# A change to a kernel

A Trainium2 kernel in Tile. Each change is traced through the code before it is run; then its result is given, and at the end why.

## The inputs

From the reference program:

~~~python
D_MODEL = 1024
BATCH = 1
SEQ = 1024
DEPTH = 1
DEC_BATCH = 8
DEC_SEQ = 1
PAST_LEN = 8192
PAGE_SIZE = 128
A_HEADS = 4
A_DK = 128
A_DV = 128
A_KWIDTH = A_HEADS * A_DK
A_WIDTH = A_HEADS * A_DV
CONV_WIDTH = 4
CONV_CH = 2 * A_KWIDTH + A_WIDTH
DELTA_CHUNK = 64
B_GROUPS = 4
B_WIDTH = D_MODEL // 2
B_CHUNK = 128
MEM_LEN = 256
C_HEADS = 4
C_DH = 128
C_WIDTH = C_HEADS * C_DH
N_BRANCH = 3
EPS = 1e-6
SPLIT_SIZES = (A_KWIDTH, A_KWIDTH, A_WIDTH, A_HEADS, A_HEADS, A_WIDTH,
               B_WIDTH, B_WIDTH, B_WIDTH, C_WIDTH, C_WIDTH, N_BRANCH * D_MODEL)
IN_COLS = sum(SPLIT_SIZES)
kernel_name = "hybrid_delta_chunkmlp_memxattn_step"
_first_inputs = setup_inputs
_narrow_inputs = setup_inputs
~~~

## The kernel

This version passes the check below. Parts that the changes do not touch are left out, as marked.

~~~python
from contextlib import ExitStack
import numpy as np
import concourse.bass as bass
import concourse.bacc as bacc
import concourse.tile as tile
from concourse import mybir
from concourse._compat import with_exitstack
from concourse.bass_utils import run_bass_kernel_spmd
from concourse.masks import make_identity
F32 = mybir.dt.float32
F32R = mybir.dt.float32r
I32 = mybir.dt.int32
AF = mybir.ActivationFunctionType
ALU = mybir.AluOpType
AX = mybir.AxisListType
PSUM = bass.MemoryType.PSUM
DRAM = bass.MemoryType.DRAM
P = 128
D = 1024
T = 1024
NB = 8
NT = T + NB
KT = D // P
NW = 344
NS = 3
H = 4
CC = 8
MEM = 256
EPS = 1e-6
DKS = 128 ** -0.5
NEG = -1.0e30
PARTS = [slice(0, 256), slice(256, 512), slice(512, 768), slice(768, NT)]
O_Q, O_K, O_V, O_AB, O_AG = 0, 512, 1024, 1536, 1544
O_BU, O_BV, O_BG, O_CQ, O_CG, O_MG = 2056, 2568, 3080, 3592, 4104, 4616
_INS = [
# ... lines 36 to 59 left out
_OUTS = [
# ... lines 61 to 70 left out
def lay_in(inputs):
    a = {n: np.asarray(v) for n, v in inputs.items()}
    def by_part(v):
        return v.reshape(-1, P).T
    out = dict(a)
    x = np.concatenate([a["x_prompt"].reshape(T, D), a["x_sample"].reshape(NB, D)])
    x = x.T.reshape(KT, P, NT).transpose(1, 0, 2)
    out["x_t"] = np.concatenate([x[:, :, s].reshape(P, -1) for s in PARTS], axis=1)
    w = a["w_in"].reshape(D, 7688)
    def tiles(w):
        return w.reshape(-1, P, w.shape[1] // P, P).transpose(2, 1, 0, 3).reshape(w.shape[1] // P, P, -1)
    kv = a["w_mem_kv"].reshape(D, D)
    v = kv[:, 512:].reshape(4, 2, P, 512).transpose(0, 2, 1, 3).reshape(4, P, -1)
    out["w_tiles"] = np.concatenate([tiles(w[:, :O_AB]), tiles(w[:, O_AG:]), tiles(kv[:, :512]), v])
    out["w_ab"] = w[:, O_AB:O_AG].reshape(KT, P, 8).transpose(1, 0, 2)
    out["w_br"] = np.stack([tiles(a[n].reshape(512, D)) for n in ("w_br_a", "w_br_b", "w_br_c")])
    out["mem_t"] = a["mem_prompt"].reshape(MEM, D).T.reshape(KT, P, MEM).transpose(1, 0, 2)
    out["cols"] = np.concatenate(
        [by_part(a[n]) for n in ("norm_g", "mem_norm_g", "b_gate", "conv_w", "a_norm_g")], axis=1
    )
    out["conv_old"] = a["state_conv"].reshape(24, 12, P).transpose(2, 1, 0)
    out["w_spatial_t"] = a["w_spatial"].reshape(H, P, P).transpose(2, 0, 1)
    return {n: np.ascontiguousarray(out[n].reshape(shape)) for n, shape in _INS}
def lay_out(r):
    new = r["conv_new"].T
    return (
# ... lines 97 to 102 left out
        r["sd_sample"].reshape(1, NB, H, P, P),
        np.concatenate([r["conv_kept"], new[3:, None]], axis=1).reshape(1, NB, 3, 1536),
        r["cv_sample"].reshape(1, NB, 1, 512),
    )
class Streams:
    def __init__(self):
        self.items = []
    def add(self, gen):
        self.items.append([gen, 0])
    def tick(self):
        for it in list(self.items):
            if it[1] > 0:
                it[1] -= 1
                continue
            try:
                it[1] = next(it[0]) or 0
            except StopIteration:
                self.items.remove(it)
    def until(self, cond):
        while not cond():
            assert self.items
            self.tick()
@with_exitstack
def tile_mixer_step(ctx: ExitStack, tc: tile.TileContext, a):
    nc = tc.nc
    V, S, G, PE, SP = nc.vector, nc.scalar, nc.gpsimd, nc.tensor, nc.sync
    ctx.enter_context(tc.manual_schedule())
    run = Streams()
    tick = run.tick
    done = set()
    def pool(name, bufs=1, **kw):
        return tc.tile_pool(name=name, bufs=bufs, **kw)
    def scoped(st, name, bufs=1, side="left"):
        return st.enter_context(pool(name, bufs, side=side, reuse_waits="tile"))
    const = ctx.enter_context(pool("const"))
    hst = ExitStack()
    big = scoped(hst, "big", side="right")
    wp = ctx.enter_context(pool("wp", 2))
    sm = ctx.enter_context(pool("sm", 2))
    dr = ctx.enter_context(pool("dr", 1, space=DRAM))
    ps = ctx.enter_context(pool("ps", 1, space=PSUM))
    def pj():
        return ps.tile([P, 512], F32, tag="pj", name="pj", bufs=2)
    def tp():
        return ps.tile([P, 512], F32, tag="tp", name="tp", bufs=2)
    def dl():
        return ps.tile([P, 512], F32, tag="dl", name="dl", bufs=4)
    def f32(ap):
        return ap.bitcast(F32)
    def split(hi, lo, src):
        S.copy(out=hi, in_=src)
        V.tensor_tensor(out=lo, in0=src, in1=f32(hi), op=ALU.subtract)
    def rsqrt_ops(out, x, tag):
        t = sm.tile([P, x.shape[1]], F32, tag=tag + "_t", name="rs_t")[: x.shape[0]]
        yield V.tensor_scalar(
            out=out.bitcast(I32), in0=x.bitcast(I32), scalar1=-0.5,
            scalar2=float(0x5F3759DF), op0=ALU.mult, op1=ALU.add,
        )
        for _ in range(3):
            yield V.tensor_tensor(out=t, in0=out, in1=out, op=ALU.mult)
            yield V.scalar_tensor_tensor(out=t, in0=t, scalar=0.5, in1=x, op0=ALU.mult, op1=ALU.mult)
            yield V.scalar_tensor_tensor(
                out=out, in0=t, scalar=1.5, in1=out, op0=ALU.subtract, op1=ALU.mult, reverse0=True
            )
    def rsqrt(out, x, tag):
        for _ in rsqrt_ops(out, x, tag):
            pass
    def rsqrt_slow(out, x, tag, per=4):
        for i, _ in enumerate(rsqrt_ops(out, x, tag)):
            if i % per == per - 1:
                yield
    ident = const.tile([P, P], F32, name="ident")
    make_identity(nc, ident)
    ones = const.tile([P, P], F32, name="ones")
    G.memset(ones, 1.0)
    colv = const.tile([P, 89], F32, name="colv")
    c_mn, c_bg, c_cw, c_an = 8, 16, 40, 88
    hTh = big.tile([P, KT, NT], F32R, name="hTh")
    hTl = big.tile([P, KT, NT], F32R, name="hTl")
    def transpose(out, in_):
        p = in_.shape[0]
        PE.transpose(out, in_, ident[:p, :p])
    gate_col = [(br, f) for br in (0, 2, 1) for f in range(KT)]
    n_gate = [1]
    def gates(n):
        n_gate[0] += n
        return [("gate", i) for i in range(n_gate[0] - n, n_gate[0])]
# ... lines 190 to 205 left out
    def w_of(kind, i):
        if kind == "br":
            br, f = gate_col[i]
            return a["w_br"][br, f], H
        if kind == "gate":
            br, f = gate_col[i]
            return a["w_tiles"][36 + br * KT + f], KT
        return a["w_tiles"][tile0[kind] + i], KT
    order = [(k, i) + w_of(k, i) for k, i in sum(plan_a, []) + plan_c + plan_m]
    raws, splits, w_pos = {}, {}, [0]
    def w_load(i, eng=None):
        if i < len(order) and i not in raws:
            nk = order[i][3]
            raws[i] = wp.tile([P, KT, P], F32, tag="raw", name="raw", bufs=4)[:, :nk]
            (eng or S).dma_start(out=raws[i].rearrange("p k n -> p (k n)"), in_=order[i][2])
    def w_split(i, slow=True, eng=V, pool=wp):
        if i < len(order) and i not in splits:
            nk = order[i][3]
            hi = pool.tile([P, KT, P], F32R, tag="whi", name="whi")[:, :nk]
            lo = pool.tile([P, KT, P], F32R, tag="wlo", name="wlo")[:, :nk]
            splits[i] = (hi, lo)
            S.copy(out=hi, in_=raws[i])
            if slow:
                yield
            eng.tensor_tensor(out=lo, in0=raws[i], in1=f32(hi), op=ALU.subtract)
    def w_next(*key, now=False):
        i = w_pos[0]
        w_pos[0] += 1
        assert order[i][:2] == key
        w_load(i + 2)
        w_load(i + 3)
        for _ in w_split(i, slow=False):
            pass
        def ahead():
            if not now:
                yield
            yield from w_split(i + 1)
        run.add(ahead())
        return splits.pop(i)
    def mm3(out, wh, wl, rh, rl, nk, ticks=True):
        ops = [(w(k), r(k)) for w, r in ((wh, rh), (wh, rl), (wl, rh)) for k in range(nk)]
        for i, (w, r) in enumerate(ops):
            PE.matmul(out, lhsT=w, rhs=r, start=(i == 0), stop=(i == len(ops) - 1))
            if ticks and i % 6 == 5:
                tick()
    def h_group(w, n, sl=None):
        sl = sl or slice(n * NW, (n + 1) * NW)
        o = pj()[:, :sl.stop - sl.start]
        mm3(o, lambda k: w[0][:, k], lambda k: w[1][:, k], lambda k: hTh[:, k, sl], lambda k: hTl[:, k, sl], KT)
        return sl, o
    def project(kind, i, evac):
        w = w_next(kind, i)
        for n in range(NS):
            evac(n, *h_group(w, n))
    def spread(np_, rs, tiles):
        t = dl()
        at = 0
        for i, n in tiles:
            dg = np_.tile([P, P], F32, tag="dg", name="dg", bufs=2)[:n, :n]
            V.tensor_scalar(out=dg, in0=ident[:n, :n], scalar1=rs[:n, i:i + 1], scalar2=None, op0=ALU.mult)
            PE.matmul(t[:, at:at + n], lhsT=ones[:n], rhs=dg, start=True, stop=True)
            at += n
        return t[:, :at]
    def scale(x, r, col, k):
        V.scalar_tensor_tensor(
            out=x[:, k], in0=x[:, k], scalar=colv[:, col + k:col + k + 1], in1=r, op0=ALU.mult, op1=ALU.mult
        )
    def mem_norm(np_, srcs, dst_h, dst_l):
        ss = np_.tile([P, 2], F32, tag="nss", name="mss")
        r = np_.tile([P, 2], F32, tag="nrs", name="mrs")
        xt = np_.tile([P, KT, MEM], F32, name="memT", bufs=1)
        xs = []
        for i, src in enumerate(srcs):
            x = np_.tile([P, D], F32, tag="x", name="x")
            SP.dma_start(out=x, in_=src)
            xs.append(x)
        SP.dma_start(out=xt, in_=a["mem_t"])
        yield 6
        for i, x in enumerate(xs):
            S.activation(out=x, in_=x, func=AF.Square, accum_out=ss[:, i:i + 1])
            yield 1
        V.tensor_scalar(out=ss, in0=ss, scalar1=1.0 / D, scalar2=EPS, op0=ALU.mult, op1=ALU.add)
        yield from rsqrt_slow(r, ss, "m", 2)
        t = spread(np_, r, [(0, P), (1, P)])
        yield 1
        for b in range(2):
            ks = slice(b * 4, b * 4 + 4)
            for k in range(b * 4, b * 4 + 4):
                scale(xt, t, c_mn, k)
                if k % 2:
                    yield
            split(dst_h[:, ks], dst_l[:, ks], xt[:, ks])
            yield 1
        done.add("mem")
    warm = const.tile([P, 1], F32, name="warm")
    S.activation(out=warm, in_=ones[:, 0:1], func=AF.Silu)
    nst = ExitStack()
    np_ = scoped(nst, "norm", side="right")
    srcs = [a["x_prompt"][i * P:(i + 1) * P] for i in range(CC)] + [a["x_sample"]]
    rows = [P] * CC + [NB]
    part = PARTS
    in_part = [(0, 1), (2, 3), (4, 5), (6, 7, 8)]
    xT = [np_.tile([P, KT, s.stop - s.start], F32, name=f"xT{n}") for n, s in enumerate(part)]
    xin = {}
    def x_load(*tiles):
        for i in tiles:
            x = xin[i] = np_.tile([P, D], F32, tag="x", name="x", bufs=5)
            SP.dma_start(out=x[:rows[i]], in_=srcs[i])
    def xt_load(n):
        SP.dma_start(
            out=xT[n].rearrange("p k n -> p (k n)"), in_=a["x_t"][:, KT * part[n].start:KT * part[n].stop]
        )
    x_load(0, 1)
    xt_load(0)
    SP.dma_start(out=colv, in_=a["cols"])
    w_load(0, SP)
    x_load(2, 3)
    w_load(1, SP)
    xt_load(1)
    w_load(2, SP)
    x_load(4)
    nss = np_.tile([P, 9], F32, name="nss")
    nrs = np_.tile([P, 9], F32, name="nrs")
    V.memset(nss, 1.0)
    xst = ExitStack()
    xp = scoped(xst, "xp")
    scT = xp.tile([P, 12, 24], F32, name="scT")
    wab = xp.tile([P, KT, 8], F32, name="wab")
    wab2 = xp.tile([P, KT, 16], F32R, name="wab2")
    def n_square(i):
        x = xin[i][:rows[i]]
        S.activation(out=x, in_=x, func=AF.Square, accum_out=nss[:rows[i], i:i + 1])
    def n_newton(n):
        sl = slice(in_part[n][0], in_part[n][-1] + 1)
        x = nss[:, sl]
        V.tensor_scalar(out=x, in0=x, scalar1=1.0 / D, scalar2=EPS, op0=ALU.mult, op1=ALU.add)
        yield from rsqrt_ops(nrs[:, sl], x, f"n{n}")
    def n_split(n, b, eng=V):
        ks = slice(b * 4, b * 4 + 4)
        x, hi, lo = xT[n][:, ks], hTh[:, ks, part[n]], hTl[:, ks, part[n]]
        S.copy(out=hi, in_=x)
        eng.tensor_tensor(out=lo, in0=x, in1=f32(hi), op=ALU.subtract)
    def n_part(n):
        x = xT[n]
        r = spread(np_, nrs, [(i, rows[i]) for i in in_part[n]])
        yield
        for k in range(KT):
            scale(x, r, 0, k)
            if k % 2:
                yield
        n_split(n, 0)
        n_split(n, 1)
        done.add(("norm", n))
    n_square(0)
    n_square(1)
    for _ in n_newton(0):
        pass
    wsp = [w_split(0, eng=G), w_split(1, eng=G)]
    next(wsp[0])
    for _ in n_part(0):
        pass
    next(wsp[0], None)
    next(wsp[1])
    n_square(2)
    n_square(3)
    next(wsp[1], None)
    for _ in w_split(2, slow=False, eng=G, pool=np_):
        pass
    xt_load(2)
    x_load(5, 6)
    xt_load(3)
    x_load(7, 8)
    w_load(3)
    SP.dma_start(out=wab, in_=a["w_ab"])
    SP.dma_start(out=scT, in_=a["conv_old"])
    SP.dma_start(out=a["conv_kept"], in_=a["state_conv"][:, 1:3, :])
    def norm_gen():
        for n in range(1, 4):
            yield
            for i, _ in enumerate(n_newton(n)):
                if i % 4 == 3:
                    yield
            yield from n_part(n)
            if n < 3:
                for i in in_part[n + 1]:
                    n_square(i)
        split(wab2[:, :, 0:8], wab2[:, :, 8:16], wab)
    run.add(norm_gen())
    ya_d, bv_d, ug_d, yc_d, yb_d = (
        [dr.tile([P, NT], F32, name=f"{n}{h}") for h in range(H)] for n in ("ya", "bv", "ug", "yc", "yb")
    )
    gate_d = {}
    def stage():
        return wp.tile([P, NT], F32, tag="stg", name="stg", bufs=3)
    def bc4(x):
        return x.unsqueeze(2).to_broadcast([P, x.shape[1], P])
    dst = ExitStack()
    kq_t, v_t, kq_s = {}, {}, {}
    xraw = {}
    def conv_gen(ti, dstk, raw, key):
        SP.dma_start(out=a["conv_new"][ti * P:(ti + 1) * P], in_=raw[:, T:T + 3 + NB])
        cw = [colv[:, c_cw + j * 12 + ti:c_cw + j * 12 + ti + 1] for j in range(4)]
        d = dstk[:, :T]
        s = scT[:, ti].rearrange("p (b j) -> p j b", j=3)
        e = dstk[:, T:NT]
        if key[0] == "q":
            tmp = xp.tile([P, T], F32, tag="cvt", name="cvt", bufs=1)
            for j in range(4):
                for c in range(0, T, 512):
                    cs = slice(c, c + 512)
                    x = raw[:, j + c:j + c + 512]
                    o = tmp[:, cs] if j else d[:, cs]
                    G.tensor_tensor(out=o, in0=x, in1=cw[j].to_broadcast([P, 512]), op=ALU.mult)
                    if j:
                        G.tensor_tensor(out=d[:, cs], in0=d[:, cs], in1=o, op=ALU.add)
        else:
            V.tensor_scalar(out=d, in0=raw[:, 0:T], scalar1=cw[0], scalar2=None, op0=ALU.mult)
        V.tensor_scalar(out=e, in0=s[:, 0], scalar1=cw[0], scalar2=None, op0=ALU.mult)
        yield
        for j in range(1, 4):
            if key[0] != "q":
                V.scalar_tensor_tensor(out=d, in0=raw[:, j:j + T], scalar=cw[j], in1=d, op0=ALU.mult, op1=ALU.add)
            x = s[:, j] if j < 3 else raw[:, 3 + T:3 + NT]
            V.scalar_tensor_tensor(out=e, in0=x, scalar=cw[j], in1=e, op0=ALU.mult, op1=ALU.add)
            yield 1
        yield 10 if key[0] == "q" else 2
        S.activation(out=dstk, in_=dstk, func=AF.Silu)
        done.add(key)
    def qkv_tile(name, h):
        if name == "k":
            kq_t[h] = xp.tile([P, 2, NT], F32, tag="kq", name="kq")
            v_t[h] = xp.tile([P, NT], F32, tag="vt", name="vt")
        ti, dstk = {
            "k": (4 + h, kq_t[h][:, 0]),
            "v": (8 + h, v_t[h]),
            "q": (h, kq_t[h][:, 1]),
        }[name]
        raw = xp.tile([P, 3 + NT], F32, tag="xraw", name="xraw", bufs=2)
        G.memset(raw[:, 0:3], 0.0)
        def evac(n, sl, o):
            S.copy(out=raw[:, 3 + sl.start:3 + sl.stop], in_=o)
            if n == NS - 1:
                run.add(conv_gen(ti, dstk, raw, (name, h)))
        return evac
    bv0 = stage()
    evacs = [
        qkv_tile("k", 0), qkv_tile("v", 0), lambda n, sl, o: S.copy(out=bv0[:, sl], in_=o),
    ]
    w_pos[0] = 3
    w3 = [splits.pop(i) for i in range(3)]
    for n in range(4):
        run.until(lambda: ("norm", n) in done)
        for i, (w, ev) in enumerate(zip(w3, evacs)):
            ev(NS - 1 if n == 3 else 0, *h_group(w, n, part[n]))
            if n == 3 and i == 0:
                w_load(4)
            if n == 3 and i == 1:
                for _ in w_split(3, slow=False):
                    pass
    SP.dma_start(out=bv_d[0], in_=bv0)
    run.until(lambda: not any(g for g in run.items if g[0].__name__ == "norm_gen"))
    nst.close()
    project("q", 0, qkv_tile("q", 0))
    dp = scoped(dst, "dp")
    mask = dp.tile([P, P], F32, name="mask")
    G.memset(mask, 0.0)
    G.affine_select(
        out=mask, in_=mask, pattern=[[1, P]], compare_op=ALU.is_ge, fill=NEG, base=0, channel_multiplier=-1
    )
    ut = dp.tile([P, P], F32, name="ut")
    G.affine_select(
        out=ut, in_=ones, pattern=[[1, P]], compare_op=ALU.is_ge, fill=0.0, base=0, channel_multiplier=-1
    )
    al_bc = dp.tile([P, 2, H], F32, name="al_bc")
    SP.dma_start(out=al_bc[:, 0], in_=a["a_log"].partition_broadcast(P))
    SP.dma_start(out=al_bc[:, 1], in_=a["dt_bias"].partition_broadcast(P))
    U = dp.tile([P, CC, P], F32, name="U")
    G.memset(U, 0.0)
    TA = dp.tile([64, CC, 64], F32, name="TA")
    G.memset(TA, 0.0)
    ab = dp.tile([16, 9 * P], F32, tag="r", name="ab")
    G.memset(ab[:, NT:], 0.0)
    beta = dp.tile([P, H, 9], F32, name="beta")
    g = dp.tile([P, H, 9], F32, name="g")
    gc = dp.tile([P, H, CC], F32, name="gc")
    eg = dp.tile([P, H, CC], F32, name="eg")
    egl = dp.tile([P, H, CC], F32, name="egl")
    ekd = dp.tile([P, H, CC], F32, name="ekd")
    gcd = dr.tile([32, P], F32, name="gcd")
    bs = dp.tile([P, H, NB], F32, name="bs")
    as_ = dp.tile([P, H, NB], F32, name="as_")
    for n in range(NS):
        sl = slice(n * NW, (n + 1) * NW)
        o = pj()[:16, :NW]
        for k in range(KT):
            PE.matmul(o, lhsT=wab2[:, k], rhs=hTh[:, k, sl], start=(k == 0), stop=False)
            PE.matmul(o, lhsT=wab2[:, k], rhs=hTl[:, k, sl], start=False, stop=(k == KT - 1))
            if k % 3 == 2:
                tick()
        S.copy(out=ab[:, sl], in_=o)
    def gates_gen():
        sel = dp.tile([16, 8], F32, name="sel")
        V.tensor_tensor(out=sel, in0=ident[:16, 0:8], in1=ident[:16, 8:16], op=ALU.add)
        yield
        t = tp()
        for i in range(9):
            PE.matmul(t[:, i * 8:(i + 1) * 8], lhsT=ab[:, i * P:(i + 1) * P], rhs=sel, start=True, stop=True)
        abt = dp.tile([P, 2, H, 9], F32, name="abt")
        V.tensor_copy(out=abt, in_=t[:, :72].rearrange("p (i t h) -> p t h i", i=9, t=2))
        yield
        S.activation(out=beta, in_=abt[:, 0], func=AF.Exp, scale=-1.0)
        z = abt[:, 1]
        V.tensor_tensor(out=z, in0=z, in1=al_bc[:, 1].unsqueeze(2).to_broadcast([P, H, 9]), op=ALU.add)
        e1 = dp.tile([P, H, 9], F32, name="e1")
        V.tensor_scalar(out=e1, in0=z, scalar1=-1.0, scalar2=None, op0=ALU.mult)
        V.tensor_tensor(out=e1, in0=z, in1=e1, op=ALU.min)
        S.activation(out=e1, in_=e1, func=AF.Exp)
        S.activation(out=al_bc[:, 0], in_=al_bc[:, 0], func=AF.Exp)
        yield
        V.tensor_scalar(out=beta, in0=beta, scalar1=1.0, scalar2=None, op0=ALU.add)
        V.reciprocal(out=beta, in_=beta)
        s1 = dp.tile([P, H, 9], F32, name="s1")
        V.tensor_scalar(out=s1, in0=e1, scalar1=2.0, scalar2=None, op0=ALU.add)
        V.reciprocal(out=s1, in_=s1)
        V.tensor_tensor(out=s1, in0=s1, in1=e1, op=ALU.mult)
        s2 = dp.tile([P, H, 9], F32, name="s2")
        V.tensor_tensor(out=s2, in0=s1, in1=s1, op=ALU.mult)
        V.tensor_scalar(out=e1, in0=s2, scalar1=2.0 / 17.0, scalar2=None, op0=ALU.mult)
        yield
        for m in range(15, 1, -2):
# ... lines 536 to 538 left out
        V.scalar_tensor_tensor(out=e1, in0=e1, scalar=2.0, in1=s1, op0=ALU.add, op1=ALU.mult)
        V.scalar_tensor_tensor(out=z, in0=z, scalar=0.0, in1=e1, op0=ALU.max, op1=ALU.add)
# ... lines 541 to 543 left out
        gp = dp.tile([P, H, CC], F32, name="gp")
        V.tensor_copy(out=gp, in_=g[:, :, :CC])
        gpf = gp.rearrange("p h c -> p (h c)")
        yield 3
        t = tp()
        PE.matmul(t[:, 0:32], lhsT=ut, rhs=gpf, start=True, stop=True)
        PE.matmul(t[:, 32:64], lhsT=ones, rhs=gpf, start=True, stop=True)
        PE.matmul(t[:32, 128:256], lhsT=gpf, rhs=ut, start=True, stop=True)
        gcr = dp.tile([32, P], F32, name="gcr")
        S.copy(out=gcr, in_=t[:32, 128:256])
        SP.dma_start(out=gcd, in_=gcr)
        sbg = dr.tile([NB, 2, H], F32, name="sbg")
        SP.dma_start(out=sbg[:, 0], in_=beta[:NB, :, 8])
        SP.dma_start(out=sbg[:, 1], in_=g[:NB, :, 8])
        tg = t[:, 32:64].rearrange("p (h c) -> p h c", h=H)
        V.tensor_copy(out=gc, in_=t[:, 0:32].rearrange("p (h c) -> p h c", h=H))
        V.tensor_tensor(out=ekd, in0=tg, in1=gc, op=ALU.subtract)
        S.activation(out=egl, in_=tg, func=AF.Exp)
        S.activation(out=eg, in_=gc, func=AF.Exp)
        S.activation(out=ekd, in_=ekd, func=AF.Exp)
        sbb = dp.tile([P, NB, 2, H], F32, name="sbb")
        SP.dma_start(out=sbb, in_=sbg.rearrange("b t h -> (b t h)").partition_broadcast(P))
        done.add("gates")
        yield 5
        V.tensor_copy(out=bs, in_=sbb[:, :, 0].rearrange("p b h -> p h b"))
        S.activation(out=as_, in_=sbb[:, :, 1].rearrange("p b h -> p h b"), func=AF.Exp)
        done.add("sgates")
    ag_t = {}
    def sample_gen(h):
        kq, vs = kq_s[h]
        ks, qs = kq[:, 0], kq[:, 1]
        st = dp.tile([P, NB, P], F32, tag="st", name="st")
        SP.dma_start(out=st, in_=a["state_delta"][:, h].rearrange("b k v -> k b v"))
        pr = sm.tile([P, 3, NB], F32, tag="pr", name="pr")
        V.tensor_tensor(out=pr[:, 0], in0=ks, in1=ks, op=ALU.mult)
        V.tensor_tensor(out=pr[:, 1], in0=qs, in1=qs, op=ALU.mult)
        V.tensor_tensor(out=pr[:, 2], in0=ks, in1=qs, op=ALU.mult)
        yield 1
        t = tp()
        PE.matmul(t[:, 0:24], lhsT=ones, rhs=pr.rearrange("p t b -> p (t b)"), start=True, stop=True)
        ssn = sm.tile([P, 24], F32, tag="ssn", name="ssn")
        V.tensor_scalar(out=ssn, in0=t[:, 0:24], scalar1=EPS, scalar2=None, op0=ALU.add)
        kqd = sm.tile([P, NB], F32, tag="kqd", name="kqd")
        V.tensor_copy(out=kqd, in_=t[:, 16:24])
        yield
        rn = sm.tile([P, 16], F32, tag="rn", name="rn")
        yield from rsqrt_slow(rn, ssn[:, 0:16], "ds")
        V.tensor_scalar(out=rn[:, 8:16], in0=rn[:, 8:16], scalar1=DKS, scalar2=None, op0=ALU.mult)
        kqn = sm.tile([P, 2, NB], F32, tag="kqn", name="kqn")
        V.tensor_tensor(out=kqn, in0=kq, in1=rn.rearrange("p (t b) -> p t b", t=2), op=ALU.mult)
        V.tensor_tensor(out=kqd, in0=kqd, in1=rn[:, 0:8], op=ALU.mult)
        V.tensor_tensor(out=kqd, in0=kqd, in1=rn[:, 8:16], op=ALU.mult)
        yield 1
        while "sgates" not in done:
            yield
        r = tp()[:, 0:16].rearrange("p (b t) -> p t b", t=2)
        for b in range(NB):
            PE.matmul(r[:, :, b], lhsT=st[:, b], rhs=kqn[:, :, b], start=True, stop=True)
        d = sm.tile([P, NB], F32, tag="dd", name="dd")
        V.tensor_tensor(out=d, in0=r[:, 0], in1=as_[:, h], op=ALU.mult)
        o = sm.tile([P, NB], F32, tag="do", name="do")
        V.tensor_tensor(out=o, in0=r[:, 1], in1=as_[:, h], op=ALU.mult)
        V.tensor_tensor(out=d, in0=vs, in1=d, op=ALU.subtract)
        V.tensor_tensor(out=d, in0=d, in1=bs[:, h], op=ALU.mult)
        yield
        V.tensor_tensor(out=kqd, in0=kqd, in1=d, op=ALU.mult)
        V.tensor_tensor(out=o, in0=o, in1=kqd, op=ALU.add)
        o2 = sm.tile([P, NB], F32, tag="do2", name="do2")
        V.tensor_tensor(out=o2, in0=o, in1=o, op=ALU.mult)
        yield 1
        t = tp()
        PE.matmul(t[:, 0:8], lhsT=ones, rhs=o2, start=True, stop=True)
        transpose(t[:NB, P:2 * P], d)
        drow = dp.tile([NB, P], F32, tag="drow", name="drow", bufs=2)
        S.copy(out=drow, in_=t[:NB, P:2 * P])
        V.tensor_scalar(out=o2, in0=t[:, 0:8], scalar1=1.0 / P, scalar2=EPS, op0=ALU.mult, op1=ALU.add)
        dd = dr.tile([NB, P], F32, tag="ddr", name="ddr", bufs=4)
        SP.dma_start(out=dd, in_=drow)
        dbc = dp.tile([P, NB, P], F32, tag="dbc", name="dbc")
        SP.dma_start(out=dbc, in_=dd.rearrange("b v -> (b v)").partition_broadcast(P))
        ro = sm.tile([P, NB], F32, tag="dro", name="dro")
        yield
        yield from rsqrt_slow(ro, o2, "do")
        V.tensor_tensor(out=o, in0=o, in1=ro, op=ALU.mult)
        yield
        V.tensor_tensor(out=st, in0=st, in1=bc4(as_[:, h]), op=ALU.mult)
# ... lines 630 to 636 left out
        SP.dma_start(out=a["sd_sample"][:, h].rearrange("b k v -> k b v"), in_=st)
        while ("ag", h) not in done:
            yield
        V.scalar_tensor_tensor(
            out=ag_t[h][:, T:NT], in0=o, scalar=colv[:, c_an:c_an + 1], in1=ag_t[h][:, T:NT], op0=ALU.mult, op1=ALU.mult
        )
        done.add(("sample", h))
    def junk():
        return dp.tile([P, P], F32, tag="junk", name="junk", bufs=2)
    def delta_gen(h):
        while not {("k", h), ("v", h), ("q", h), "gates"} <= done:
            yield
        yield 1
        kq, vt = kq_t[h], v_t[h]
        kqs = sm.tile([P, 2, NB], F32, tag="kqs", name="kqs")
        G.tensor_copy(out=kqs, in_=kq[:, :, T:NT])
        vss = sm.tile([P, NB], F32, tag="vss", name="vss")
        G.tensor_copy(out=vss, in_=vt[:, T:NT])
        kq_s[h] = (kqs, vss)
        gcb = dp.tile([P, CC, P], F32, tag="gcb", name="gcb")
        SP.dma_start(out=gcb, in_=gcd[h * CC:(h + 1) * CC].rearrange("c i -> (c i)").partition_broadcast(P))
        E = dp.tile([P, CC, P], F32, tag="E", name="E")
        ss = sm.tile([P, 2, CC], F32, tag="ss", name="ss")
        Kg = dp.tile([P, CC, P], F32, tag="Kg", name="Kg")
        kd = dp.tile([P, CC, P], F32, tag="kd", name="kd")
        r = dp.tile([P, CC, P], F32, tag="r", name="r")
        ssk = sm.tile([P, CC], F32, tag="ssk", name="ssk")
        cj = sm.tile([P, CC], F32, tag="cj", name="cj")
        ck = sm.tile([P, CC], F32, tag="ck", name="ck")
        nk = sm.tile([P, CC], F32, tag="nk", name="nk")
        halves = [slice(0, 4), slice(4, 8)]
        kt = []
        for cs in halves:
            t = dl().rearrange("p (c n) -> p c n", c=4)
            kt.append(t)
            for c in range(4):
                cc = cs.start + c
                transpose(t[:, c], kq[:, 0, cc * P:(cc + 1) * P])
            for c in range(4):
                cc = cs.start + c
                S.activation(out=junk(), in_=t[:, c], func=AF.Square, accum_out=ss[:, 0, cc:cc + 1])
            V.tensor_tensor(out=Kg[:, cs], in0=t, in1=bc4(eg[:, h, cs]), op=ALU.mult)
            yield 1
        for c in range(CC):
            V.scalar_tensor_tensor(
                out=E[:, c], in0=gcb[:, c], scalar=gc[:, h, c:c + 1], in1=mask, op0=ALU.subtract, op1=ALU.add
            )
            if c % 4 == 3:
                yield
        S.activation(out=E, in_=E, func=AF.Exp)
        S.activation(out=gcb, in_=gcb, func=AF.Exp)
        V.tensor_scalar(out=ssk, in0=ss[:, 0], scalar1=EPS, scalar2=None, op0=ALU.add)
        V.reciprocal(out=cj, in_=ssk)
        V.tensor_tensor(out=cj, in0=cj, in1=beta[:, h, :CC], op=ALU.mult)
        V.tensor_tensor(out=ck, in0=cj, in1=ekd[:, h], op=ALU.mult)
        yield
        LA = dp.tile([P, 2, CC, P], F32, tag="LA", name="LA")
        for c in range(CC):
            t = dl()[:, :256].rearrange("p (t i) -> p t i", t=2)
            sl = slice(c * P, (c + 1) * P)
            PE.matmul(t, lhsT=kq[:, 0, sl], rhs=kq[:, :, sl], start=True, stop=True)
            V.scalar_tensor_tensor(
# ... lines 699 to 701 left out
            if c % 2 == 1:
                yield
        bsl = [slice(32 * b, 32 * b + 32) for b in range(4)]
        b0, b1, b2, b3 = bsl
        ld = dr.tile([CC, 4, 32, 32], F32, tag="ld", name="ld", bufs=2)
        for b in range(4):
            SP.dma_start(out=ld[:, b].rearrange("c j i -> j c i"), in_=LA[bsl[b], 0, :, bsl[b]])
        Lt = dp.tile([P, 32, 32], F32, tag="E", name="Lt")
# ... lines 710 to 712 left out
        X = dp.tile([P, 8, 32], F32, tag="X", name="X")
        G.memset(X, 0.0)
        for q in range(4):
            G.memset(X[bsl[q]].rearrange("p m i -> p (m i)")[:, q:256:36], 1.0)
        for cs, t in zip(halves, kt):
            V.tensor_tensor(out=kd[:, cs], in0=t, in1=bc4(ck[:, cs]), op=ALU.mult)
            yield
        yield from rsqrt_slow(nk, ssk, "nk")
        V.tensor_tensor(out=nk, in0=nk, in1=ssk, op=ALU.mult)
# ... lines 722 to 739 left out
        V.tensor_tensor(out=gcb, in0=qg, in1=gcb, op=ALU.mult)
        yield
        ssq = sm.tile([P, CC], F32, tag="ssq", name="ssq")
        V.tensor_scalar(out=ssq, in0=ss[:, 1], scalar1=EPS, scalar2=None, op0=ALU.add)
        rq = sm.tile([P, CC], F32, tag="rq", name="rq")
        yield from rsqrt_slow(rq, ssq, "rq")
        V.tensor_scalar(out=rq, in0=rq, scalar1=DKS, scalar2=None, op0=ALU.mult)
        yield 2
        for j in range(31):
            m, n = j // 4 + 1, 31 - j
            tm = dp.tile([P, 256], F32, tag="itmp", name="itmp", bufs=2)[:, :m * n].rearrange("p (m n) -> p m n", m=m)
# ... lines 751 to 759 left out
        ud = dr.tile([CC, 4, 8, 4, 32], F32, tag="ud", name="ud", bufs=2)
# ... lines 761 to 766 left out
        T2 = dp.tile([P, CC, 32], F32, tag="T2", name="T2")
        V.transpose(out=TA[b0, :, b0], in_=U[b0, :, b0])
        V.transpose(out=T2[b2], in_=U[b2, :, b2])
        V.transpose(out=TA[b1, :, b1], in_=U[b1, :, b1])
        yield 1
        pn = dp.tile([P, CC, 32], F32, tag="pn", name="pn")
# ... lines 773 to 777 left out
        S.mul(out=pn[b1], in_=t1[b1], mul=-1.0)
        V.tensor_scalar(out=pn[b3], in0=t2[b3], scalar1=-1.0, scalar2=None, op0=ALU.mult)
# ... lines 780 to 786 left out
        V.tensor_copy(out=TA[b1, :, b0], in_=t3[b1, 0])
        S.copy(out=U[b2, :, b3], in_=t4[b2])
        S.copy(out=U[b0, :, b1], in_=t3[b0, 1])
        yield 1
        lo_, hi_ = slice(0, 64), slice(64, 128)
        p2 = dp.tile([P, CC, 64], F32, tag="p2", name="p2")
# ... lines 793 to 795 left out
        S.mul(out=p2[hi_], in_=t1[hi_], mul=-1.0)
# ... lines 797 to 800 left out
        V.tensor_copy(out=U[lo_, :, hi_], in_=t1[lo_])
# ... lines 802 to 810 left out
        sso = sm.tile([P, CC], F32, tag="sso", name="sso")
        Sc = None
        for c in range(CC):
# ... lines 814 to 817 left out
            y = dp.tile([P, P], F32, tag="y", name="y", bufs=2)
# ... lines 819 to 822 left out
            Sn = dp.tile([P, P], F32, tag="S", name="S", bufs=2)
# ... lines 824 to 835 left out
        SP.dma_start(out=a["sd_prompt"][h], in_=Sc)
        ms = sm.tile([P, CC], F32, tag="ms", name="ms")
        V.tensor_tensor(out=ms, in0=rq, in1=rq, op=ALU.mult)
        V.tensor_tensor(out=ms, in0=ms, in1=sso, op=ALU.mult)
        V.tensor_scalar(out=ms, in0=ms, scalar1=1.0 / P, scalar2=EPS, op0=ALU.mult, op1=ALU.add)
        ro = sm.tile([P, CC], F32, tag="ro", name="ro")
        yield from rsqrt_slow(ro, ms, "ro")
        V.tensor_tensor(out=ro, in0=ro, in1=rq, op=ALU.mult)
        V.tensor_tensor(out=o_t, in0=o_t, in1=bc4(ro), op=ALU.mult)
# ... lines 845 to 858 left out
        SP.dma_start(out=ya_d[h], in_=ag_t[h])
        done.add(("delta", h))
    def delta_all():
        yield from gates_gen()
        for h in range(H):
            yield from delta_gen(h)
    def gate_tile(i, t):
        br, f = gate_col[i]
        b = c_bg + br * 8 + f
        project("gate", i, lambda n, sl, o: S.copy(out=t[:, sl], in_=o))
        return dict(out=t, in_=t, func=AF.Sigmoid, bias=colv[:, b:b + 1])
    def gate_spill(i, t, act):
        yield 2
        S.activation(**act)
        gate_d[i] = dr.tile([P, NT], F32, name=f"gate{i}")
        SP.dma_start(out=gate_d[i], in_=t)
    ug_t = {}
    def job(kind, i):
        if kind in ("k", "v", "q"):
            project(kind, i, qkv_tile(kind, i))
        elif kind == "ag":
            t = dp.tile([P, NT], F32, tag="agt", name="agt", bufs=2)
# ... lines 881 to 905 left out
    kTh = kvp.tile([P, H, MEM], F32R, name="kTh")
    kTl = kvp.tile([P, H, MEM], F32R, name="kTl")
    vh = kvp.tile([P, 2, H, P], F32R, name="vh")
    vl = kvp.tile([P, 2, H, P], F32R, name="vl")
    kst = ExitStack()
    mnp = scoped(kst, "memkv", 2, side="right")
    memTh = mnp.tile([P, KT, MEM], F32R, name="memTh", bufs=1)
    memTl = mnp.tile([P, KT, MEM], F32R, name="memTl", bufs=1)
# ... lines 914 to 916 left out
    wsT = bp.tile([P, H, P], F32, name="wsT")
    SP.dma_start(out=wsT, in_=a["w_spatial_t"])
    ws00 = bp.tile([NB, 2, H], F32, name="ws00")
    SP.dma_start(out=ws00[:, 0], in_=a["w_spatial"][:, 0, 0].partition_broadcast(NB))
    SP.dma_start(out=ws00[:, 1], in_=a["b_spatial"][:, 0].partition_broadcast(NB))
    bsp = bp.tile([P, H, P], F32, name="bsp")
    SP.dma_start(out=bsp, in_=a["b_spatial"].rearrange("g t -> (g t)").partition_broadcast(P))
    ln_bc = bp.tile([P, 2, 512], F32, name="ln_bc")
    SP.dma_start(out=ln_bc[:, 0], in_=a["ln_v_g"].partition_broadcast(P))
    SP.dma_start(out=ln_bc[:, 1], in_=a["ln_v_b"].partition_broadcast(P))
# ... lines 927 to 931 left out
    def b_gen():
        yield 14
        vn = []
        def b_load(i):
            n = P if i < 8 else NB
            bt = bp.tile([P, H, P], F32, tag="bt", name="bt", bufs=2)[:, :, :n]
            for g_ in range(H):
                SP.dma_start(out=bt[:, g_], in_=bv_d[g_][:, i * P:i * P + n])
            return bt
        nxt = b_load(0)
        yield 3
        for i in range(9):
# ... lines 944 to 950 left out
            v = bp.tile([P, 512], F32, name=f"vn{i}")[:n]
            S.copy(out=v, in_=t)
            yield 1
            st6 = sm.tile([P, 6], F32, tag="st6", name="st6")[:n]
            V.bn_stats(out=st6, in_=v)
            mv = sm.tile([P, 2], F32, tag="mv", name="mv")[:n]
            V.bn_aggr(out=mv, in_=st6)
            ve = sm.tile([P, 1], F32, tag="ve", name="ve")[:n]
            V.tensor_scalar(out=ve, in0=mv[:, 1:2], scalar1=EPS, scalar2=None, op0=ALU.add)
            yield
            rs = sm.tile([P, 1], F32, tag="lrs", name="lrs")[:n]
# ... lines 962 to 968 left out
        SP.dma_start(out=a["cv_sample"], in_=vn[8])
        sv = bp.tile([P, H, P], F32, tag="bt", name="sv", bufs=2)[:NB]
# ... lines 971 to 974 left out
        V.tensor_tensor(out=sv, in0=sv, in1=ws00[:, 1].unsqueeze(2).to_broadcast([NB, H, P]), op=ALU.add)
        yield
        for g_ in range(H):
            ug = bp.tile([P, NT], F32, tag="ug", name="ug")
# ... lines 979 to 981 left out
            for half in range(2):
# ... lines 983 to 986 left out
                s = bp.tile([P, 512], F32, tag="sp", name="sp")
# ... lines 988 to 1000 left out
    vrow = mnp.tile([P, 2, 512], F32, name="vrow", bufs=1)
    v_ps = []
    def v_gen():
        for m in range(2):
            S.copy(out=vrow[:, m], in_=v_ps[m])
            yield
            split(vh[:, m], vl[:, m], vrow[:, m].rearrange("p (h d) -> p h d", h=H))
            yield
        SP.dma_start(out=a["mv_prompt"].rearrange("(m p) c -> p m c", p=P), in_=vrow)
        done.add("v")
    def kv_job(j):
        run.until(lambda: "mem" in done)
        w = w_next("kv", j, now=True)
        if j < H:
            o = pj()[:, :MEM]
            mm3(o, lambda k: w[0][:, k], lambda k: w[1][:, k], lambda k: memTh[:, k], lambda k: memTl[:, k], KT)
            kv = mnp.tile([P, MEM], F32, tag="kvT", name="kvT")
# ... lines 1018 to 1041 left out
    def sm_max(s, n):
        mx = sm.tile([P, 1], F32, tag="mx", name="mx", bufs=3)[:n]
        V.tensor_reduce(out=mx, in_=s, axis=AX.X, op=ALU.max, negate=True)
        V.tensor_scalar(out=mx, in0=mx, scalar1=DKS, scalar2=None, op0=ALU.mult)
        return mx
    def sm_exp(p, s, mx):
        su = sm.tile([P, 1], F32, tag="sum", name="sum", bufs=3)[: s.shape[0]]
        S.activation(out=p, in_=s, func=AF.Exp, bias=mx, scale=DKS, accum_out=su)
        return su
    def sm_norm(p, su):
        V.reciprocal(out=su, in_=su)
        V.tensor_scalar(out=p, in0=p, scalar1=su, scalar2=None, op0=ALU.mult)
    q_t, y_t = {}, {}
    def cache_load(src, h, hb):
        t = cp.tile([P, 4, 2, P], F32, tag="kv", name="kvt", bufs=3)
        for m in range(2):
            SP.dma_start(
                out=t[:, :, m], in_=src[hb * 4:hb * 4 + 4, m * P:(m + 1) * P, h].rearrange("b p d -> p b d")
            )
        return t
    def csample_gen(h):
# ... lines 1063 to 1069 left out
        qrow = cp.tile([NB, MEM], F32, tag="qp", name="qrow")[:, :P]
        S.copy(out=qrow, in_=t[:NB, :P])
        qd = dr.tile([NB, P], F32, tag="qd", name="qd", bufs=4)
        SP.dma_start(out=qd, in_=qrow)
        qb = cp.tile([P, NB, P], F32, tag="qb", name="qb")
        SP.dma_start(out=qb, in_=qd.rearrange("b v -> (b v)").partition_broadcast(P))
        vts = [cache_load(a["cache_mem_v"], h, 0)]
        yield 6
        sc = sm.tile([P, 2, NB], F32, tag="sc", name="sc")
# ... lines 1079 to 1093 left out
        pb = cp.tile([NB, MEM], F32, tag="qp", name="pb")
# ... lines 1095 to 1101 left out
        pT = cp.tile([P, 2, NB, 32], F32, tag="pTs", name="pTs")
        G.memset(pT, 0.0)
        V.tensor_copy(out=pT[:, :, :, 0], in_=t[:, :2 * NB].rearrange("p (m b) -> p m b", m=2))
        yield 2
        so = cp.tile([P, 2, P], F32, tag="so", name="so")
# ... lines 1107 to 1127 left out
    def att_gen(h):
        qh, ql, _ = q_t[h]
        pth, ptl, tt = {}, {}, {}
        pq = {}
        for i in range(CC + 3):
            if i < CC:
# ... lines 1134 to 1138 left out
                p = cp.tile([P, MEM], F32, tag="p", name="p", bufs=4)
# ... lines 1140 to 1142 left out
            if i >= 3:
                j = i - 3
                half, jj = j // 4, j % 4
                if jj == 0:
                    pth[half] = cp.tile([P, 2, 512], F32R, tag="pth", name="pth")
                    ptl[half] = cp.tile([P, 2, 512], F32R, tag="ptl", name="ptl")
# ... lines 1149 to 1170 left out
        SP.dma_start(out=yc_d[h], in_=y_t[h])
        done.add(("att", h))
    def cq(h):
        qh = cp.tile([P, NT], F32R, tag="qh", name="qh")
        ql = cp.tile([P, NT], F32R, tag="ql", name="ql")
        qsm = sm.tile([P, NB], F32, tag="qsm", name="qsm")
        q_t[h] = (qh, ql, qsm)
        def evac(n, sl, o):
            split(qh[:, sl], ql[:, sl], o)
            if n == NS - 1:
                S.copy(out=qsm, in_=o[:, NW - NB:])
                done.add(("cq", h))
                run.add(att_gen(h))
        project("cq", h, evac)
    def cg(h):
        yf = stage()
        y_t[h] = yf
        def evac(n, sl, o):
            S.copy(out=yf[:, sl], in_=o)
            if n == NS - 1:
                S.activation(out=yf, in_=yf, func=AF.Silu)
                done.add(("cg", h))
        project("cg", h, evac)
    def csample_all():
        for h in range(H):
            yield from csample_gen(h)
# ... lines 1197 to 1200 left out
    def load_y(yp, src, br):
        hs, ls = [], []
        for k in range(H):
            raw = stage()
            SP.dma_start(out=raw, in_=src[k])
            hi = yp.tile([P, NT], F32R, tag=f"yh{k}", name=f"yh{k}")
            lo = yp.tile([P, NT], F32R, tag=f"yl{k}", name=f"yl{k}")
# ... lines 1208 to 1228 left out
    merged = mp.tile([P, KT, NT], F32, name="merged")
    y2st = ExitStack()
    sgs = {}
    def gate_load(i):
        if i in gate_d and i not in sgs:
            sgs[i] = stage()
            SP.dma_start(out=sgs[i], in_=gate_d[i])
# ... lines 1236 to 1251 left out
    def wo_gen(ks):
        for k in ks:
            p = op if k else op1
            raw = op1.tile([P, D], F32, tag="wor", name="wor")
            SP.dma_start(out=raw, in_=wo_v[:, k])
            hi = p.tile([P, D], F32R, name=f"woh{k}", bufs=1)
            lo = p.tile([P, D], F32R, name=f"wol{k}", bufs=1)
# ... lines 1259 to 1265 left out
    def m_split(i, ks=slice(0, KT)):
        if i not in m_hl:
            m_hl[i] = [op1.tile([P, KT, P], F32R, tag=n, name=n, bufs=2) for n in ("mh", "ml")]
        mh, ml = m_hl[i]
        split(mh[:, ks], ml[:, ks], merged[:, ks, i * P:(i + 1) * P])
# ... lines 1271 to 1277 left out
    for i in range(3 * KT):
# ... lines 1279 to 1281 left out
        if i == 2 * KT:
            run.until(lambda: 1 in y_hl)
            y2st.close()
            op1 = scoped(mst, "op1", 2)
            op = ctx.enter_context(pool("op", 2, side="right", reuse_waits="tile"))
            run.add(wo_gen(range(KT)))
        gate_load(i)
# ... lines 1289 to 1292 left out
    fg_bc = op.tile([P, D], F32, name="fg_bc", bufs=1)
    SP.dma_start(out=fg_bc, in_=a["final_norm_g"].partition_broadcast(P))
    sel8 = op.tile([16, NB], F32, name="sel8", bufs=1)
    V.tensor_tensor(out=sel8, in0=ident[:16, 0:8], in1=ident[:16, 8:16], op=ALU.add)
    halves = [slice(0, 512), slice(512, 1024)]
    def finish(i, o, xr, n):
        yo = op1.tile([P, D], F32, tag="wor", name="junk")[:n]
        ss = sm.tile([P, 2], F32, tag="fss", name="fss")[:n]
# ... lines 1301 to 1308 left out
        V.tensor_tensor(out=yo[:, 512:], in0=xr[:, 512:], in1=fg_bc[:n, 512:], op=ALU.mult)
# ... lines 1310 to 1313 left out
        r = sm.tile([P, 1], F32, tag="frs", name="frs")[:n]
        yield from rsqrt_slow(r, ss[:, 1:2], "n")
        out = a["y_prompt"][i * P:(i + 1) * P] if i < 8 else a["y_sample"]
        S.mul(out=yo[:, 512:], in_=yo[:, 512:], mul=r)
        S.dma_start(out=out[:, 512:], in_=yo[:, 512:])
# ... lines 1319 to 1321 left out
        SP.dma_start(out=out[:, :512], in_=yo[:, :512])
    def x_again(src, n):
        xr = stage()[:n, :D]
        SP.dma_start(out=xr, in_=src)
        return xr
    m_split(0, slice(KT - 1, KT))
    run.until(lambda: KT - 1 in wo)
    for i in range(CC):
# ... lines 1330 to 1341 left out
        if i == CC - 2:
            xs_ = x_again(srcs[8], NB)
            ms_ = op.tile([P, KT, 16], F32R, name="msamp", bufs=1)
            split(ms_[:, :, 0:8], ms_[:, :, 8:16], merged[:, :, T:NT])
            o = []
            s16 = op1.tile([P, D], F32, tag="wor", name="s16")[:16]
# ... lines 1348 to 1363 left out
def kernel(**inputs):
# ... lines 1365 to 1367 left out
    for name, shape in _INS:
        aps[name] = nc.dram_tensor(name, list(shape), F32, kind="ExternalInput").ap()
    for name, shape in _OUTS:
        aps[name] = nc.dram_tensor(name, list(shape), F32, kind="ExternalOutput").ap()
# ... lines 1372 to 1377 left out
~~~

## The check

Each version is built for the chip and then run in the instruction-level simulator with its race detector on. The run must end, and the outputs must be finite and agree with the reference within bounds. A version can fail by a data race, a semaphore race, a deadlock, NaN or inf, wrong values, a read of memory that it has not written, or a refusal by the build. The simulator fills memory that was never written with NaN and refuses most reads of bytes that still belong to an earlier tile. Tile gives a tile its slot at its first write; tiles of one tag take their slots in the order in which the code first writes them, while other ready work may be reordered; a deadlock over slots is found when the kernel is built. The race detector takes semaphore waits and drains, with what follows from them, as order. Queue order serves between TensorE's matmuls and transposes, except in the row-tile case below; on another engine it does not order a compute instruction's write after an earlier compute instruction's read, whatever the distance. It also counts as data races, when nothing orders them, two engines on one PSUM bank and 32-partition quadrant, reads included; two matmuls from different row tiles of one tiling mode into one bank and quadrant; and two Pool instructions in which different Q7 cores both read or both write the same 16 partitions, the cores being counted from each operand's start partition. A wait on an engine's compute instruction covers its earlier compute instructions. Most reads of SBUF or PSUM bytes last written under another tensor's name are refused, padding included.

## Change 1, to the kernel above

~~~diff
--- before.py
+++ after.py
@@ -315,82 +315,69 @@
         SP.dma_start(
             out=xT[n].rearrange("p k n -> p (k n)"), in_=a["x_t"][:, KT * part[n].start:KT * part[n].stop]
         )
-    x_load(0, 1)
     xt_load(0)
     SP.dma_start(out=colv, in_=a["cols"])
     w_load(0, SP)
-    x_load(2, 3)
+    x_load(0, 1)
     w_load(1, SP)
     xt_load(1)
     w_load(2, SP)
+    x_load(2, 3)
+    xt_load(2)
     x_load(4)
+    xt_load(3)
     nss = np_.tile([P, 9], F32, name="nss")
     nrs = np_.tile([P, 9], F32, name="nrs")
     V.memset(nss, 1.0)
+    rbc = np_.tile([P, NT], F32, name="rbc")
     xst = ExitStack()
     xp = scoped(xst, "xp")
     scT = xp.tile([P, 12, 24], F32, name="scT")
     wab = xp.tile([P, KT, 8], F32, name="wab")
     wab2 = xp.tile([P, KT, 16], F32R, name="wab2")
-    def n_square(i):
-        x = xin[i][:rows[i]]
-        S.activation(out=x, in_=x, func=AF.Square, accum_out=nss[:rows[i], i:i + 1])
+    def n_square(*tiles):
+        for i in tiles:
+            x = xin[i][:rows[i]]
+            S.activation(out=x, in_=x, func=AF.Square, accum_out=nss[:rows[i], i:i + 1])
     def n_newton(n):
         sl = slice(in_part[n][0], in_part[n][-1] + 1)
         x = nss[:, sl]
         V.tensor_scalar(out=x, in0=x, scalar1=1.0 / D, scalar2=EPS, op0=ALU.mult, op1=ALU.add)
-        yield from rsqrt_ops(nrs[:, sl], x, f"n{n}")
-    def n_split(n, b, eng=V):
-        ks = slice(b * 4, b * 4 + 4)
-        x, hi, lo = xT[n][:, ks], hTh[:, ks, part[n]], hTl[:, ks, part[n]]
-        S.copy(out=hi, in_=x)
-        eng.tensor_tensor(out=lo, in0=x, in1=f32(hi), op=ALU.subtract)
-    def n_part(n):
-        x = xT[n]
-        r = spread(np_, nrs, [(i, rows[i]) for i in in_part[n]])
-        yield
+        for _ in rsqrt_ops(nrs[:, sl], x, f"n{n}"):
+            pass
+        for i in in_part[n]:
+            dg = np_.tile([P, P], F32, tag="dg", name="dg", bufs=3)[:rows[i], :rows[i]]
+            V.tensor_scalar(
+                out=dg, in0=ident[:rows[i], :rows[i]], scalar1=nrs[:rows[i], i:i + 1], scalar2=None, op0=ALU.mult
+            )
+            dgs[i] = dg
+    def n_spread(n):
+        t = tp()[:, :part[n].stop - part[n].start]
+        at = 0
+        for i in in_part[n]:
+            PE.matmul(t[:, at:at + rows[i]], lhsT=ones[:rows[i]], rhs=dgs[i], start=True, stop=True)
+            at += rows[i]
+        S.copy(out=rbc[:, part[n]], in_=t)
+    def hi_raw(n):
         for k in range(KT):
-            scale(x, r, 0, k)
-            if k % 2:
-                yield
-        n_split(n, 0)
-        n_split(n, 1)
-        done.add(("norm", n))
-    n_square(0)
-    n_square(1)
-    for _ in n_newton(0):
-        pass
-    wsp = [w_split(0, eng=G), w_split(1, eng=G)]
-    next(wsp[0])
-    for _ in n_part(0):
-        pass
-    next(wsp[0], None)
-    next(wsp[1])
-    n_square(2)
-    n_square(3)
-    next(wsp[1], None)
-    for _ in w_split(2, slow=False, eng=G, pool=np_):
-        pass
-    xt_load(2)
-    x_load(5, 6)
-    xt_load(3)
-    x_load(7, 8)
-    w_load(3)
-    SP.dma_start(out=wab, in_=a["w_ab"])
-    SP.dma_start(out=scT, in_=a["conv_old"])
-    SP.dma_start(out=a["conv_kept"], in_=a["state_conv"][:, 1:3, :])
-    def norm_gen():
-        for n in range(1, 4):
-            yield
-            for i, _ in enumerate(n_newton(n)):
-                if i % 4 == 3:
-                    yield
-            yield from n_part(n)
-            if n < 3:
-                for i in in_part[n + 1]:
-                    n_square(i)
-        split(wab2[:, :, 0:8], wab2[:, :, 8:16], wab)
-    run.add(norm_gen())
+            S.mul(out=hTh[:, k, part[n]], in_=xT[n][:, k], mul=colv[:, k:k + 1])
+    def lo_raw(n):
+        for k in range(KT):
+            V.scalar_tensor_tensor(
+                out=hTl[:, k, part[n]], in0=xT[n][:, k], scalar=colv[:, k:k + 1], in1=f32(hTh[:, k, part[n]]),
+                op0=ALU.mult, op1=ALU.subtract,
+            )
+    def n_scale(n):
+        for k in range(KT):
+            scale(xT[n], rbc[:, part[n]], 0, k)
+    def n_again(n):
+        for b in range(2):
+            ks = slice(b * 4, b * 4 + 4)
+            split(hTh[:, ks, part[n]], hTl[:, ks, part[n]], xT[n][:, ks])
+    dgs = {}
+    t = tp()
+    for i in range(12):
+        PE.matmul(t[:, :P], lhsT=ident, rhs=ones, start=True, stop=True)
     ya_d, bv_d, ug_d, yc_d, yb_d = (
         [dr.tile([P, NT], F32, name=f"{n}{h}") for h in range(H)] for n in ("ya", "bv", "ug", "yc", "yb")
     )
@@ -442,30 +429,104 @@
         }[name]
         raw = xp.tile([P, 3 + NT], F32, tag="xraw", name="xraw", bufs=2)
         G.memset(raw[:, 0:3], 0.0)
-        def evac(n, sl, o):
-            S.copy(out=raw[:, 3 + sl.start:3 + sl.stop], in_=o)
+        def evac(n, sl, o, scaled=True):
+            if scaled:
+                S.copy(out=raw[:, 3 + sl.start:3 + sl.stop], in_=o)
+            else:
+                V.tensor_tensor(out=raw[:, 3 + sl.start:3 + sl.stop], in0=o, in1=rbc[:, sl], op=ALU.mult)
             if n == NS - 1:
                 run.add(conv_gen(ti, dstk, raw, (name, h)))
         return evac
     bv0 = stage()
     evacs = [
-        qkv_tile("k", 0), qkv_tile("v", 0), lambda n, sl, o: S.copy(out=bv0[:, sl], in_=o),
+        qkv_tile("k", 0), qkv_tile("v", 0),
+        lambda n, sl, o, scaled: V.tensor_tensor(out=bv0[:, sl], in0=o, in1=rbc[:, sl], op=ALU.mult),
     ]
-    w_pos[0] = 3
+    held = {}
+    def raw_group(n, i, w):
+        o = (pj if n % 2 == 0 and i < 2 else dl)()[:, :part[n].stop - part[n].start]
+        sl = part[n]
+        mm3(o, lambda k: w[0][:, k], lambda k: w[1][:, k], lambda k: hTh[:, k, sl], lambda k: hTl[:, k, sl], KT)
+        held[n, i] = o
+    def raw_evac(n, tiles=(0, 1, 2)):
+        for i in tiles:
+            evacs[i](NS - 1 if n == 3 else 0, part[n], held.pop((n, i)), False)
+    w_pos[0] = 4
+    wsp = [w_split(0), w_split(1), w_split(2, pool=np_)]
+    next(wsp[0])
+    hi_raw(0)
+    next(wsp[1])
+    lo_raw(0)
+    next(wsp[0], None)
+    next(wsp[1], None)
+    next(wsp[2])
+    next(wsp[2], None)
     w3 = [splits.pop(i) for i in range(3)]
+    raw_group(0, 0, w3[0])
+    hi_raw(1)
+    w_load(3, SP)
+    n_square(0, 1)
+    raw_group(0, 1, w3[1])
+    lo_raw(1)
+    raw_group(0, 2, w3[2])
+    n_newton(0)
+    x_load(5, 6)
+    hi_raw(2)
+    raw_group(1, 0, w3[0])
+    lo_raw(2)
+    n_square(2, 3)
+    raw_group(1, 1, w3[1])
+    n_spread(0)
+    raw_evac(0)
+    n_newton(1)
+    raw_group(1, 2, w3[2])
+    hi_raw(3)
+    n_square(4, 5)
+    lo_raw(3)
+    raw_group(2, 0, w3[0])
+    n_spread(1)
+    raw_evac(1)
+    n_newton(2)
+    x_load(7, 8)
+    w_load(4, SP)
+    w_load(5, SP)
+    SP.dma_start(out=wab, in_=a["w_ab"])
+    SP.dma_start(out=scT, in_=a["conv_old"])
+    SP.dma_start(out=a["conv_kept"], in_=a["state_conv"][:, 1:3, :])
+    raw_group(2, 1, w3[1])
+    n_square(6, 7, 8)
+    n_scale(0)
+    raw_group(2, 2, w3[2])
+    n_spread(2)
+    raw_evac(2)
+    n_newton(3)
+    raw_group(3, 0, w3[0])
+    for _ in w_split(3, slow=False):
+        pass
+    n_spread(3)
+    raw_evac(3, (0,))
+    raw_group(3, 1, w3[1])
+    raw_evac(3, (1,))
+    n_scale(1)
+    raw_group(3, 2, w3[2])
+    raw_evac(3, (2,))
+    SP.dma_start(out=bv_d[0], in_=bv0)
+    w = splits.pop(3)
+    e_q = None
     for n in range(4):
-        run.until(lambda: ("norm", n) in done)
-        for i, (w, ev) in enumerate(zip(w3, evacs)):
-            ev(NS - 1 if n == 3 else 0, *h_group(w, n, part[n]))
-            if n == 3 and i == 0:
-                w_load(4)
-            if n == 3 and i == 1:
-                for _ in w_split(3, slow=False):
-                    pass
-    SP.dma_start(out=bv_d[0], in_=bv0)
-    run.until(lambda: not any(g for g in run.items if g[0].__name__ == "norm_gen"))
+        raw_group(n, 0, w)
+        if n == 0:
+            run.until(lambda: ("k", 0) in done)
+            e_q = qkv_tile("q", 0)
+        e_q(NS - 1 if n == 3 else 0, part[n], held.pop((n, 0)), False)
+        n_again(n)
+        if n < 2:
+            n_scale(n + 2)
+        if n == 2:
+            for _ in w_split(4, slow=False):
+                pass
+            split(wab2[:, :, 0:8], wab2[:, :, 8:16], wab)
     nst.close()
-    project("q", 0, qkv_tile("q", 0))
     dp = scoped(dst, "dp")
     mask = dp.tile([P, P], F32, name="mask")
     G.memset(mask, 0.0)
~~~

### Trace

1. Hunks in order.
 - Loads: `x_load`, `xt_load` and `w_load` calls are reordered; `rbc` [128,1032] F32 is added to pool norm. Tag `x` still has 5 slots.
 - `n_square` takes several tiles. `n_newton` runs to the end and also writes `dg` diagonals (tag `dg`, now 3 slots).
 - `n_spread` uses a `tp` bank and writes `rbc`. `hi_raw`/`lo_raw` write unnormalised `x*g` into `hTh`/`hTl`. `n_scale`/`n_again` normalise later.
 - Twelve unread matmuls go into a `tp` bank. `norm_gen`, `n_split`, `n_part` and the Pool weight subtractions go.
 - `evac` gains `scaled`; `raw_group`/`raw_evac` hold PSUM tiles from `pj` and `dl`.
 - `w_pos[0] = 4`; a straight-line schedule replaces the stream, and q 0 runs by parts before `nst.close()`.

2. Algebra. The old h is `x*g*r`, with r one value per token (column). `hi_raw` and `lo_raw` give a pair whose sum is `x*g`, because `lo_raw` computes `xT*colv - f32(hTh)`. The matmul contracts over channels, so r can be applied to output columns, as `in0=o, in1=rbc[:, sl]` does. `rbc` comes from `ones` times diag(r), so every partition holds r. The first sixteen bytes of a column are not special: the last part is 768:1032, with rows 128, 128 and 8, total 264, and `rbc[:, part[3]]` matches it. No wrong scale here.

3. Does later code see normalised h? `n_scale(0)` follows `raw_evac(1)`, `n_scale(1)` follows part 3's second evacuation, and `n_scale(2)` and `n_scale(3)` are issued in q trips 0 and 1. `n_again(n)` runs in each trip n: trip 0 uses scaled xT0, trip 1 xT1, trip 2 xT2, trip 3 xT3. Each scale is once only and comes before its split. In trip n, `raw_group(n, 0, w)` reads the raw pair before `n_again(n)` overwrites that part; the write after read is a tracked tile dependency. `lo_raw(n)` also precedes `n_scale(n)`, so xT is unscaled when needed. The `ab` matmuls come after all four parts.

4. Could held PSUM tiles deadlock?
 - `pj` (2): (0,0), (0,1); then (2,0) after `raw_evac(0)`, (2,1) likewise.
 - `dl` (4): (0,2), (1,0), (1,1), then (1,2) as the fourth. Next is (2,2), after `raw_evac(0)` and `raw_evac(1)`; then (3,0), (3,1), (3,2), all with earlier readers already issued. q trips 0 and 2 take `pj`, 1 and 3 take `dl`, each evacuated at once.
 - `tp` (2): the warm tile, spread 0, spread 1 (warm slot), and so on. Each spread is read by `S.copy(out=rbc...)`; the warm tile has only TensorE accessors.
 No slot waits for a reader that is issued later.

5. Tag `dg`, 3 slots. Newton 0 writes 0 and 1; Newton 1, after `n_spread(0)`, writes 2 and 3, the latter on tile 0's slot. Newton 2 follows `n_spread(1)`; Newton 3 writes 6, 7, 8 after `n_spread(2)` has consumed 4 and 5. Three live tiles fill three slots exactly. The 8-row case uses `ones[:8]` with an [8,8] diagonal.

6. Tag `x`, 5 slots. Tiles 0 to 4 fill them. `x_load(5, 6)` reuses 0 and 1 after `n_square(0, 1)`; `x_load(7, 8)` reuses 2 and 3 after `n_square(2, 3)`. Squares 4,5 and 6,7,8 come after their loads. Is there a cycle through the SP queue? SP waits at `x_load(5, 6)` for ScalarE squares whose inputs, and `xt_load(0)` to `xt_load(3)` before them, are earlier on SP. There is none.

7. Weights. `raw` has 4 slots: 0 to 3, then 4 and 5 replace 0 and 1, whose split readers were issued. `whi` in wp has 2: splits 0 and 1; split 2 sits in norm. `w_split(3)` reuses w3[0]'s slot and comes after `raw_group(3, 0, ...)`, its last use. `w_split(4)` reuses w3[1]'s and comes after `raw_group(3, 1, ...)`. `splits[4]` stays for the next `w_next`, which starts at index 4, loads 6 and 7, and finds raws[5] for its look-ahead. The count `w_pos[0] = 4` equals the old state after `project("q", 0, ...)`.

8. `xraw`, 2 slots: k 0 and v 0 hold both, and q 0 needs k's. `run.until(lambda: ("k", 0) in done)` runs before `qkv_tile("q", 0)`, so every read of k's raw, its DMA included, is already issued. At that point the stream holds conv_gen entries, so `assert self.items` is not tripped; k's own generator remains until it sets done. `scT` and `colv` are loaded before conv_gen emits. k's conv starts only after its four evacuations, with `NS - 1 if n == 3 else 0`.

9. Operands. VectorE reads one PSUM input with `rbc` in SBUF, which the Trainium skill's page "PSUM — Partial Sum Buffer" permits (at most one PSUM tensor input). `S.mul` with a [128,1] multiplier also occurs in `finish`, with `mul=r`. `hTh` and `hTl` are written through F32R outputs. Spreads write disjoint columns with start and stop set, and that page states a start clears bits, not data, so earlier columns survive. No Pool instruction touches PSUM.

10. Closing norm. `nst.close()` now comes after q 0. Users of norm tiles are xT, `rbc`, `dg`, nss, nrs, x and the third weight pair, all issued by trip 3. The q conv left on the stream reads only `xp`, `colv` and `scT`. No generator named norm_gen remains, so dropping its wait loses nothing; `wab` is loaded before its split in trip 2.

11. Space, growth 4128 + 512 = 4640 bytes. Sum while norm is open: big 66048; norm x 20480, xT 33024, weight pair 8192, nss/nrs 128, dg 1536, rbc 4128 = 67488; wp 16384 + 16384 + 12384 = 45152; xp, with its two 4160-byte raw slots, 1152 + 256 + 512 + 8256 + 4128 + 8320 + 4096 = 26720; const 1440. Total 206848. Printed `sm` tags, padded to 32 bytes, come to about 3456, giving about 210304 against about 208 KiB. About 2,500 bytes remain, but any `sm` tag or constant tile that only left-out lines make is not counted. It fits as printed; narrow margin.

12. Weighing. Slots, order and algebra close. The riskiest new access is q 0 reading raw `hTh`/`hTl` just before `n_again` overwrites them; the line order `raw_group(n, 0, w)`, then `n_again(n)`, closes it. The remaining doubt is the space margin of step 11. The forecast is that the version passes.

Verdict before the run: it passes the check (chance of passing: 83 in 100).

### Result

The version passed the check.

## Why change 1 passed

A near version deadlocked:

~~~text
DeadlockException: Deadlock detected!
Tile xraw_682 (needed by I-683, InstMemset from kernel.py::431) is waiting for a slot of tag 'xraw' (without tag= or offset=, a tile's tag is its name) of pool 'xp' (bufs=2); all of that tag's slots are held by xraw_160, xraw_162.
Tile pj_778 (needed by I-779, InstMatmult from kernel.py::248) is waiting for a slot of tag 'pj' (without tag= or offset=, a tile's tag is its name) of pool 'ps' (bufs=2); all of that tag's slots are held by pj_684, pj_736.
If the tiles on a line above must be live at the same time, raise bufs= for their tag or give some of them another tag.
  line 1430, in kernel: with tile.TileContext(nc) as tc:
~~~

From that version to this one:

~~~diff
--- before.py
+++ after.py
@@ -449,7 +449,7 @@
         mm3(o, lambda k: w[0][:, k], lambda k: w[1][:, k], lambda k: hTh[:, k, sl], lambda k: hTl[:, k, sl], KT)
         held[n, i] = o
-    def raw_evac(n):
-        for i, ev in enumerate(evacs):
-            ev(NS - 1 if n == 3 else 0, part[n], held.pop((n, i)), False)
+    def raw_evac(n, tiles=(0, 1, 2)):
+        for i in tiles:
+            evacs[i](NS - 1 if n == 3 else 0, part[n], held.pop((n, i)), False)
     w_pos[0] = 4
     wsp = [w_split(0), w_split(1), w_split(2, pool=np_)]
@@ -504,17 +504,20 @@
     for _ in w_split(3, slow=False):
         pass
+    n_spread(3)
+    raw_evac(3, (0,))
     raw_group(3, 1, w3[1])
-    n_spread(3)
+    raw_evac(3, (1,))
     n_scale(1)
     raw_group(3, 2, w3[2])
-    raw_evac(3)
+    raw_evac(3, (2,))
     SP.dma_start(out=bv_d[0], in_=bv0)
     w = splits.pop(3)
-    e_q = qkv_tile("q", 0)
+    e_q = None
     for n in range(4):
-        o = pj()[:, :part[n].stop - part[n].start]
-        sl = part[n]
-        mm3(o, lambda k: w[0][:, k], lambda k: w[1][:, k], lambda k: hTh[:, k, sl], lambda k: hTl[:, k, sl], KT)
-        e_q(NS - 1 if n == 3 else 0, sl, o, False)
+        raw_group(n, 0, w)
+        if n == 0:
+            run.until(lambda: ("k", 0) in done)
+            e_q = qkv_tile("q", 0)
+        e_q(NS - 1 if n == 3 else 0, part[n], held.pop((n, 0)), False)
         n_again(n)
         if n < 2:
~~~

The place most easily broken is q 0's `xraw`. The tag has `bufs=2`, and k 0 and v 0 fill both slots. Tile gives a slot at the first write, here `G.memset(raw[:, 0:3], 0.0)`, and frees it only after all accessors of the old tile. That rule comes from Tile's release rule and the message.

This version calls `run.until(lambda: ("k", 0) in done)` before `qkv_tile("q", 0)`, so k's conv is traced, with every read of its raw, before the memset. `raw_evac(3, (0,))` also queues that conv two matmul groups earlier. At 4 ticks a group, `raw_group(3, 1, ...)`, `raw_group(3, 2, ...)` and q's first group give 12 ticks. The conv sets done on its 11th, so `run.until` should return at once.

The near version queued k's conv in the late `raw_evac(3)` and then called `qkv_tile("q", 0)` with no tick between. I-683, the memset, waits for xraw_160 or xraw_162. Likely the rest of the cycle is VectorE order: the last read of k's raw (j=3, tick 6) is traced after q's first evacuation, which needs that memset's tile. So pj_684 and pj_736 are never evacuated and I-779 waits for pj_778.

On a chip. No chip run of this version is shown, and a pass in the simulator leaves that open.

The trace in hindsight. The forecast was right. Step 8 decided it: it names k 0 and v 0 as holding both `xraw` slots and closes on the `run.until` line, which is what the near run lacked. Step 4's PSUM recount also holds: the near version's pj shortage followed from the missing evacuations. Step 12 ranked the raw `hTh`/`hTl` read as riskiest, although the near run broke on step 8's slot. Step 11 left an open doubt over unprinted `sm` tags and constants, since its total counted printed lines only; the pass settles that the version fits.

To carry over. When a projection is moved ahead of a generator that reads an earlier tile of the same tag, check that all readers of the tile whose slot it takes are traced before its first write, counting the ticks between. Follow the engine order of any reader that would come later.
